# Filler matmuls on the TensorEngine in the waits of the sample attention and merge phases

A Trainium2 kernel in raw Bass, reviewed for correctness before it was run.

## The reference

~~~python
import jax, jax.numpy as jnp
from jax import lax
import numpy as np
D_MODEL = 1024
BATCH = 1
SEQ = 512
DEPTH = 1
DEC_BATCH = 8
DEC_SEQ = 4
PAST_LEN = 256
PAGE_SIZE = 128
PLE_DIM = 256
D_FF = 2816
GLA_HEADS = 4
GLA_DK = 64
GLA_DV = 128
GLA_RANK = 16
GLA_GATE_TEMP = 16.0
GLA_CHUNK = 64
SB_HEADS = 8
SB_DH = 64
SB_QBLOCK = 128
SB_BIAS_INIT = -8.0
EPS = 1e-6
GLA_QK_W = GLA_HEADS * GLA_DK
GLA_V_W = GLA_HEADS * GLA_DV
SB_W = SB_HEADS * SB_DH
MIX_WIDTH = GLA_V_W + SB_W
IN_SIZES = (GLA_QK_W, GLA_QK_W, GLA_V_W, GLA_V_W, GLA_RANK, SB_W, SB_W, SB_W)
IN_WIDTH = 2 * GLA_QK_W + 2 * GLA_V_W + GLA_RANK + 3 * SB_W
kernel_name = 'hymba_gla_stickbreak_macaron_decoder_step'
def rmsnorm(x, w):
    xf = x.astype(jnp.float32)
    y = xf * lax.rsqrt(jnp.mean(xf * xf, axis=-1, keepdims=True) + EPS) * w.astype(jnp.float32)
    return y.astype(x.dtype)
def swiglu(h, w_in, w_out):
    gu = h @ w_in
    g, u = jnp.split(gu, 2, axis=-1)
    return (jax.nn.silu(g) * u) @ w_out
def project(h, w_in, gate_w, gate_b):
    B, T, _ = h.shape
    z = h @ w_in
    parts = []
    off = 0
    for s in IN_SIZES:
        parts.append(z[..., off:off + s])
        off += s
    gq, gk, gv, gg, glr, sq, sk, sv = parts
    gq = gq.astype(jnp.float32).reshape(B, T, GLA_HEADS, GLA_DK) * GLA_DK ** -0.5
    gk = gk.astype(jnp.float32).reshape(B, T, GLA_HEADS, GLA_DK)
    gv = gv.astype(jnp.float32).reshape(B, T, GLA_HEADS, GLA_DV)
    la = jax.nn.log_sigmoid((glr @ gate_w + gate_b).astype(jnp.float32)) / GLA_GATE_TEMP
    la = la.reshape(B, T, GLA_HEADS, GLA_DK)
    sq = sq.reshape(B, T, SB_HEADS, SB_DH)
    sk = sk.reshape(B, T, SB_HEADS, SB_DH)
    sv = sv.reshape(B, T, SB_HEADS, SB_DH)
    return gq, gk, gv, gg, la, sq, sk, sv
def gla_chunk_step(S, chunk):
    q, k, v, la = chunk
    C = q.shape[1]
    b = jnp.cumsum(la, axis=1)
    causal = jnp.tril(jnp.ones((C, C), dtype=bool))
    diff = b[:, :, None] - b[:, None, :]
    decay = jnp.exp(jnp.where(causal[None, :, :, None, None], diff, -jnp.inf))
    att = jnp.einsum('bthd,bshd,btshd->bhts', q, k, decay)
    o = (jnp.einsum('bhts,bshv->bthv', att, v)
         + jnp.einsum('bthd,bhdv->bthv', q * jnp.exp(b), S))
    b_last = b[:, -1]
    S_new = (jnp.exp(b_last)[..., None] * S
             + jnp.einsum('bshd,bshv->bhdv', k * jnp.exp(b_last[:, None] - b), v))
    return S_new, o
def gla_prompt(q, k, v, la):
    B, T = q.shape[0], q.shape[1]
    n = T // GLA_CHUNK
    def to_chunks(a):
        return a.reshape((B, n, GLA_CHUNK) + a.shape[2:]).swapaxes(0, 1)
    S0 = jnp.zeros((B, GLA_HEADS, GLA_DK, GLA_DV), jnp.float32)
    S, o = lax.scan(gla_chunk_step, S0, (to_chunks(q), to_chunks(k), to_chunks(v), to_chunks(la)))
    o = o.swapaxes(0, 1).reshape(B, T, GLA_HEADS, GLA_DV)
    return o, S
def sb_attend(q, k, v, q_pos, k_pos, bias):
    z = (jnp.einsum('bqhd,bkhd->bhqk', q.astype(jnp.float32), k.astype(jnp.float32)) * SB_DH ** -0.5
         + bias.astype(jnp.float32)[None, :, None, None])
    valid = (k_pos[None, :] < q_pos[:, None])[None, None]
    log_stay = jnp.where(valid, jax.nn.log_sigmoid(-z), 0.0)
    after = lax.cumsum(log_stay, axis=3, reverse=True) - log_stay
    w = jnp.where(valid, jnp.exp(jax.nn.log_sigmoid(z) + after), 0.0)
    return jnp.einsum('bhqk,bkhd->bqhd', w, v.astype(jnp.float32))
def sb_prompt(q, k, v, bias):
    B, T = q.shape[0], q.shape[1]
    nb = T // SB_QBLOCK
    qb = q.reshape(B, nb, SB_QBLOCK, SB_HEADS, SB_DH).swapaxes(0, 1)
    qpos = jnp.arange(T).reshape(nb, SB_QBLOCK)
    kpos = jnp.arange(T)
    o = lax.map(lambda a: sb_attend(a[0], k, v, a[1], kpos, bias), (qb, qpos))
    return o.swapaxes(0, 1).reshape(B, T, SB_HEADS, SB_DH)
def sb_sample(q, k, v, pool_k, pool_v, page_table, bias):
    Bd, Tn = q.shape[0], q.shape[1]
    past_k = pool_k[page_table].reshape(Bd, -1, SB_HEADS, SB_DH)
    past_v = pool_v[page_table].reshape(Bd, -1, SB_HEADS, SB_DH)
    past_len = past_k.shape[1]
    k_all = jnp.concatenate([past_k, k.astype(past_k.dtype)], axis=1)
    v_all = jnp.concatenate([past_v, v.astype(past_v.dtype)], axis=1)
    q_pos = past_len + jnp.arange(Tn)
    k_pos = jnp.arange(past_len + Tn)
    return sb_attend(q, k_all, v_all, q_pos, k_pos, bias)
def merge(o_gla, g_out, o_sb, gla_norm, sb_norm, w_out, dtype):
    B, T = o_gla.shape[0], o_gla.shape[1]
    a = rmsnorm(o_gla, gla_norm).reshape(B, T, GLA_V_W) * jax.nn.silu(g_out.astype(jnp.float32))
    s = rmsnorm(o_sb, sb_norm).reshape(B, T, SB_W)
    m = jnp.concatenate([a, s], axis=-1).astype(dtype)
    return m @ w_out
def layer(x, p, lp, mix_fn):
    x = x + 0.5 * rmsnorm(swiglu(rmsnorm(x, lp['f1_pre']), lp['f1_in'], lp['f1_out']), lp['f1_post'])
    h = rmsnorm(x, lp['mix_pre'])
    gq, gk, gv, gg, la, sq, sk, sv = project(h, lp['w_in'], lp['gate_w'], lp['gate_b'])
    o_gla, o_sb, new_state = mix_fn(gq, gk, gv, la, sq, sk, sv)
    m = merge(o_gla, gg, o_sb, lp['gla_norm'], lp['sb_norm'], lp['w_out'], x.dtype)
    x = x + rmsnorm(m, lp['mix_post'])
    x = x + 0.5 * rmsnorm(swiglu(rmsnorm(x, lp['f2_pre']), lp['f2_in'], lp['f2_out']), lp['f2_post'])
    gate = jax.nn.sigmoid(rmsnorm(x, lp['ple_pre']) @ lp['ple_w_gate'])
    e = p.astype(x.dtype) @ lp['ple_w_up']
    x = x + rmsnorm(gate * e, lp['ple_post'])
    return x, new_state
def setup_inputs(seed: int = 0) -> dict:
    key = jax.random.key(seed)
    ks = jax.random.split(key, 40)
    n_pages = PAST_LEN // PAGE_SIZE
    used = DEC_BATCH * n_pages
    n_pool = used + used // 4
    def nrm(k, shape, scale=1.0):
        return jax.random.normal(k, shape, jnp.float32) * scale
    def gain(k, n):
        return 1.0 + nrm(k, (DEPTH, n), 0.05)
    page_table = jax.random.permutation(ks[0], n_pool)[:used].reshape(DEC_BATCH, n_pages).astype(jnp.int32)
    return {
        'x_prompt': nrm(ks[1], (BATCH, SEQ, D_MODEL)),
        'x_sample': nrm(ks[2], (DEC_BATCH, DEC_SEQ, D_MODEL)),
        'cache_sb_k': nrm(ks[3], (DEPTH, n_pool, PAGE_SIZE, SB_HEADS, SB_DH)),
        'cache_sb_v': nrm(ks[4], (DEPTH, n_pool, PAGE_SIZE, SB_HEADS, SB_DH)),
        'state_gla': nrm(ks[5], (DEPTH, DEC_BATCH, GLA_HEADS, GLA_DK, GLA_DV)),
        'page_table': page_table,
        'p_prompt': nrm(ks[6], (DEPTH, BATCH, SEQ, PLE_DIM)),
        'p_sample': nrm(ks[7], (DEPTH, DEC_BATCH, DEC_SEQ, PLE_DIM)),
        'f1_pre': gain(ks[8], D_MODEL),
        'f1_in': nrm(ks[9], (DEPTH, D_MODEL, 2 * D_FF), D_MODEL ** -0.5),
        'f1_out': nrm(ks[10], (DEPTH, D_FF, D_MODEL), D_FF ** -0.5),
        'f1_post': gain(ks[11], D_MODEL),
        'mix_pre': gain(ks[12], D_MODEL),
        'w_in': nrm(ks[13], (DEPTH, D_MODEL, IN_WIDTH), D_MODEL ** -0.5),
        'gate_w': nrm(ks[14], (DEPTH, GLA_RANK, GLA_QK_W), GLA_RANK ** -0.5),
        'gate_b': nrm(ks[15], (DEPTH, GLA_QK_W), 0.1),
        'gla_norm': gain(ks[16], GLA_DV),
        'sb_norm': gain(ks[17], SB_DH),
        'sb_bias': SB_BIAS_INIT + nrm(ks[28], (DEPTH, SB_HEADS), 0.1),
        'w_out': nrm(ks[18], (DEPTH, MIX_WIDTH, D_MODEL), MIX_WIDTH ** -0.5),
        'mix_post': gain(ks[19], D_MODEL),
        'f2_pre': gain(ks[20], D_MODEL),
        'f2_in': nrm(ks[21], (DEPTH, D_MODEL, 2 * D_FF), D_MODEL ** -0.5),
        'f2_out': nrm(ks[22], (DEPTH, D_FF, D_MODEL), D_FF ** -0.5),
        'f2_post': gain(ks[23], D_MODEL),
        'ple_pre': gain(ks[24], D_MODEL),
        'ple_w_gate': nrm(ks[25], (DEPTH, D_MODEL, D_MODEL), D_MODEL ** -0.5),
        'ple_w_up': nrm(ks[26], (DEPTH, PLE_DIM, D_MODEL), PLE_DIM ** -0.5),
        'ple_post': gain(ks[27], D_MODEL),
    }
def reference(x_prompt, x_sample, cache_sb_k, cache_sb_v, state_gla, page_table, p_prompt, p_sample,
              f1_pre, f1_in, f1_out, f1_post, mix_pre, w_in, gate_w, gate_b, gla_norm, sb_norm, sb_bias,
              w_out, mix_post, f2_pre, f2_in, f2_out, f2_post, ple_pre, ple_w_gate, ple_w_up, ple_post):
    xp, xs = x_prompt, x_sample
    pk_list, pv_list, ps_list, sk_list, sv_list, ss_list = [], [], [], [], [], []
    for l in range(DEPTH):
        lp = {
            'f1_pre': f1_pre[l], 'f1_in': f1_in[l], 'f1_out': f1_out[l], 'f1_post': f1_post[l],
            'mix_pre': mix_pre[l], 'w_in': w_in[l], 'gate_w': gate_w[l], 'gate_b': gate_b[l],
            'gla_norm': gla_norm[l], 'sb_norm': sb_norm[l], 'w_out': w_out[l], 'mix_post': mix_post[l],
            'f2_pre': f2_pre[l], 'f2_in': f2_in[l], 'f2_out': f2_out[l], 'f2_post': f2_post[l],
            'ple_pre': ple_pre[l], 'ple_w_gate': ple_w_gate[l], 'ple_w_up': ple_w_up[l],
            'ple_post': ple_post[l],
        }
        bias_l = sb_bias[l]
        def mix_prompt(gq, gk, gv, la, sq, sk, sv, bias_l=bias_l):
            o_gla, S = gla_prompt(gq, gk, gv, la)
            o_sb = sb_prompt(sq, sk, sv, bias_l)
            return o_gla, o_sb, (sk, sv, S)
        def mix_sample(gq, gk, gv, la, sq, sk, sv, l=l, bias_l=bias_l):
            S, o_gla = gla_chunk_step(state_gla[l].astype(jnp.float32), (gq, gk, gv, la))
            o_sb = sb_sample(sq, sk, sv, cache_sb_k[l], cache_sb_v[l], page_table, bias_l)
            return o_gla, o_sb, (sk, sv, S)
        xp, (pk, pv, ps) = layer(xp, p_prompt[l], lp, mix_prompt)
        xs, (sk_, sv_, ss) = layer(xs, p_sample[l], lp, mix_sample)
        pk_list.append(pk); pv_list.append(pv); ps_list.append(ps)
        sk_list.append(sk_); sv_list.append(sv_); ss_list.append(ss)
    return (xp, xs, jnp.stack(pk_list), jnp.stack(pv_list), jnp.stack(ps_list),
            jnp.stack(sk_list), jnp.stack(sv_list), jnp.stack(ss_list))
_drawn_inputs = setup_inputs
def setup_inputs(seed=0):
    import zlib
    import numpy as np
    out = dict(_drawn_inputs(seed))
    spreads = {}
    factors = {'gla_norm': 3.476,
     'sb_bias': 8.0,
     'f2_pre': 2.957,
     'f2_post': 4.226,
     'ple_pre': 19.1,
     'ple_post': 3.482}
    for name, (base, spread) in spreads.items():
        noise = np.random.default_rng([zlib.crc32(name.encode()), seed]).standard_normal(out[name].shape)
        drawn = base * np.exp(spread * noise) if base else spread * noise
        out[name] = __import__('jax').numpy.asarray(drawn.astype(out[name].dtype))
    for name, factor in factors.items():
        out[name] = (out[name] * factor).astype(out[name].dtype)
    return out
~~~

## The kernel before

This version passed the check below.

Parts that the change does not touch are left out, as marked.

~~~python
from contextlib import ExitStack
import concourse.bass as bass
from concourse import mybir
F32 = mybir.dt.float32
F32R = mybir.dt.float32r
I32 = mybir.dt.int32
U32 = mybir.dt.uint32
ALU = mybir.AluOpType
ACT = mybir.ActivationFunctionType
P = 128
D_MODEL = 1024
SEQ = 512
DEC_BATCH = 8
DEC_SEQ = 4
N_SAMPLE = DEC_BATCH * DEC_SEQ
T = SEQ + N_SAMPLE
HALF = T // 2
KD = D_MODEL // P
D_FF = 2816
N_PAGES = 2
PLE_DIM = 256
GLA_HEADS, GLA_DK, GLA_DV, GLA_RANK = 4, 64, 128, 16
SB_HEADS, SB_DH = 8, 64
EPS = 1e-6
MASKED = -1e30
F_TILES = D_FF // P
GROUPS = (12, 10)
G_MAX = max(GROUPS)
SLOT = 8 * 256
LEVELS = 7
CH = 128
N_CH = SEQ // CH
VEC = {"f1_pre": 0, "f1_post": 8, "mix_pre": 16, "mix_post": 24, "f2_pre": 32, "f2_post": 40,
       "ple_pre": 48, "ple_post": 56, "gate_b": 64, "gla_norm": 66, "sb_norm": 67}
N_VEC = 68
GQ, GK, GG, SQ, SK, SV, GV = 0, 2, 4, 8, 12, 16, 20
REST = 20
REST_TILE = [GV + n if n < 4 else n for n in range(REST)]
W_REST_COLS = [512 + n * P for n in range(4)] + [1024 + n * P for n in range(4)] + [1552 + n * P for n in range(12)]
GLR_COL = 1536
# ... lines 41 to 59 left out
def plan():
    at, w, t = {}, 0, 0
    parts = []
    for name in ("f1", "f2"):
# ... lines 64 to 70 left out
    for name, n_w, n_t in parts:
        at[name] = (w, t)
        w, t = w + n_w, t + n_t
    at["end"] = (w, t)
    return at
def flat(ap):
    return ap.rearrange("p a t -> p (a t)")
def build(nc, a, o):
    at = plan()
    widths = []
    for name in ("f1", "f2"):
# ... lines 82 to 85 left out
    widths += [SLOT] * 5
    n_w = at["end"][0]
    assert len(widths) == n_w
    ctx = ExitStack()
    with ctx:
        def sb(name, shape, dt=F32, where=ctx):
            return where.enter_context(nc.sbuf_tensor(name, shape, dt))
        def sem(name):
            return ctx.enter_context(nc.semaphore(name))
        PS = ctx.enter_context(nc.psum_tensor("PS", [P, 8, 512], F32))
# ... lines 96 to 98 left out
        with nc.sbuf_tensor("w_hi", [P, 2, SLOT], F32R) as w_hi, nc.sbuf_tensor("w_lo", [P, 2, SLOT], F32R) as w_lo:
# ... lines 100 to 125 left out
        with nc.sbuf_tensor("p_hi", [P, 2, T], F32R) as p_hi, nc.sbuf_tensor("p_lo", [P, 2, T], F32R) as p_lo:
            pass
        with nc.sbuf_tensor("w_extra", [P, 3 * 1280], F32R) as w_extra:
            pass
        extra = sb("extra", [P, 3 * 1280])
        with nc.sbuf_tensor("a_hi", [P, KD, T], F32R) as a_hi, nc.sbuf_tensor("a_lo", [P, KD, T], F32R) as a_lo:
# ... lines 132 to 139 left out
        with nc.sbuf_tensor("h_hi", [P, G_MAX, T], F32R) as h_hi, nc.sbuf_tensor("h_lo", [P, G_MAX, T], F32R) as h_lo:
            pass
        with nc.sbuf_tensor("proj", [P, 24, 2, HALF], F32) as proj:
            pass
        with nc.sbuf_tensor("p_raw", [P, 2, T], F32) as p_raw, nc.sbuf_tensor("e", [P, KD, 2, HALF], F32) as e:
# ... lines 145 to 160 left out
        extra_flat = extra[:]
        spare = [hold_w[:, n, (at["out"][0] + 1) % 2, :] for n in range(2)]
        sb_z = [scratch(dead, 1280 * n, [P, 1280]) for n in range(3)] + [scratch(spare[0], 0, [P, 1280])] + [
            scratch(extra_flat, 1280 * n, [P, 1280]) for n in (1, 2)]
# ... lines 165 to 169 left out
        PAGE_UNIT = [(1, 1), (1, 2), (2, 1), (2, 2), (3, 1), (3, 1), (3, 2), (3, 2)]
        raw_free = raw[:, at["out"][0] % 2, :]
        v_page = [k_nat[:, c] for c in range(N_CH)] + [raw_free[:, c * 512:(c + 1) * 512] for c in range(4)] + [
            spare[1][:, c * 512:(c + 1) * 512] for c in range(4)] + [v_nat[:, c] for c in range(N_CH)]
# ... lines 174 to 182 left out
        o_wide = scratch(dead, 0, [P, 2, 512])
        first_slot, other_slot = at["out"][0] % 2, (at["out"][0] + 1) % 2
        att = [scratch(raw[:, p, :], KD * P, [P, 8, P]) for p in range(2)]
        la_raw = [rstd[:, 1].rearrange("p a t -> p (a t)"), scratch(extra_flat, 0, [P, T])]
# ... lines 187 to 201 left out
        GLA_LEVELS = [(p, li) for p in range(2) for li in range(LEVELS + 1)]
        LEVEL_AFTER = {1: 0}
# ... lines 204 to 225 left out
        vpage_in = [sig[f"vpage_in{n}"] for n in range(16)]
        W0 = {n: v[0] for n, v in at.items()}
        T0 = {n: v[1] for n, v in at.items()}
        SQ_BASE = {0: 0, 1: 8, 3: 15, 5: 21, 7: 28}
        SUMMED = {0: 8, 1: 7, 3: 6, 5: 7, 7: 6}
        A_BASE = [0, 8, 24, 32, 48]
# ... lines 232 to 234 left out
        EDGES = {0: "in", 1: "f2_up0", 2: "gate"}
        LAST = {0: ("f1_down1", KD - 1), 1: ("out", 3), 2: ("f2_down1", KD - 1), 3: ("gate", 3)}
        def slot_pair(w):
            return w_hi[:, w % 2, :], w_lo[:, w % 2, :]
        h_flat = [t_[:].rearrange("p k t -> p (k t)") for t_ in (h_hi, h_lo)]
        PLACED = {W0["in"] + 2: (w_extra[:, 2560:2688], w_extra[:, 2688:2816]),
                  W0["rest"]: (w_extra[:, 0:KD * P], w_extra[:, KD * P:2 * KD * P]),
                  W0["gate"] + 1: (h_flat[1][:, 0:SLOT], h_flat[1][:, SLOT:2 * SLOT]),
                  W0["gate"] + 2: slot_pair(W0["embed"]), W0["gate"] + 3: slot_pair(W0["gate"])}
        for name in ("f1_down1", "f2_down1"):
            PLACED[W0[name] + KD - 1] = tuple(t_[:].rearrange("p k t -> p (k t)")[:, 0:1280] for t_ in (a_hi, a_lo))
        for w in (W0["out"] + 3, W0["f2_up0"] + 2):
            PLACED[w] = (h_flat[0][:, 8 * T:8 * T + SLOT], h_flat[1][:, 8 * T:8 * T + SLOT])
        def placed(name, st):
            w = W0[name] + st.c
            return PLACED[w] if st.i == 0 and w in PLACED else slot_pair(w)
        def half_bank(quad, c, half):
            return PS[:, 4 * quad + 2 * c + half, 0:HALF]
        TAIL = 512 - HALF
# ... lines 254 to 264 left out
        FIRST = [(0, 512, sig["first_in0"]), (512, 1024, sig["first_in1"]), (1024, 2048, sig["first_in2"])]
        block = ctx.enter_context(nc.Block())
        @block.sync
        def _(sp):
            def load(w, slot, parts, wait=True):
                if wait:
                    sp.wait_ge(sig["split_lo"], w - 1)
# ... lines 272 to 289 left out
            def stage(name, n, parts, first=0):
                w0 = W0[name]
                steps(sp, first, n, lambda st: load(w0 + st.n, st.parity(w0), parts(st, st.parity(w0))))
            def pages():
# ... lines 294 to 304 left out
                for n in range(2):
                    w = W0["out"] + n
                    load(w, w % 2, out_parts(Step(n), w % 2), wait=False)
                for j in range(4, DEC_BATCH * N_PAGES):
# ... lines 309 to 311 left out
                for j in range(DEC_BATCH * N_PAGES):
                    if j == 0:
                        full(sp, T0["natural"] + 1)
                    elif j == 4:
                        sp.wait_ge(sig["split_lo"], W0["out"] + 1)
                    elif j == 8:
                        sp.wait_ge(sig["c_full"], SB_HEADS - 1)
# ... lines 319 to 330 left out
            for name in ("f1", "f2"):
# ... lines 332 to 336 left out
                if name == "f1":
                    stage("in", 2, packed(a["w_in"], lambda st: st.n))
                    w = W0["in"] + 2
                    load(w, w % 2, [(raw[:, w % 2, c * 64:(c + 1) * 64], a["w_glr"][:, c * 64:(c + 1) * 64]) for c in range(2)])
                    for n in range(REST):
                        w = W0["rest"] + n
                        load(w, w % 2, [(raw[:, w % 2, c * 512:(c + 1) * 512], a["w_rest"][n][:, c * 512:(c + 1) * 512])
                                        for c in range(2)])
# ... lines 345 to 348 left out
                    stage("out", 4, out_parts, first=2)
            w = W0["embed"]
            load(w, w % 2, [(raw[:, w % 2, k * D_MODEL:(k + 1) * D_MODEL], a["ple_w_up"][:, k, :]) for k in range(2)])
            stage("gate", 4, packed(a["ple_w_gate"], lambda st: st.n))
# ... lines 353 to 364 left out
        def _(pe):
# ... lines 366 to 368 left out
            def open_t(t):
                open_ticket(t, t % 2, t // 2)
            def weights(w):
                pe.wait_ge(sig["split_lo"], w + 1)
            def dense(quad, pair, tiles, n_k, rhs, ready=None, width=P, only=None):
# ... lines 374 to 393 left out
            def first_sum():
                quad = sum_quad[0]
                pe.wait_ge(sig["sq_used"], 8)
                for half in range(2):
                    last = mm(PS[:, 4 * quad + 2 + half, 0:HALF], ones[:], sum_sq[:, half * HALF:(half + 1) * HALF],
                              start=True, stop=True)
                last.then_inc(sig["sum_full"], 1)
            def post_sum(j, half):
# ... lines 402 to 410 left out
            def pre_sum(j, half):
                quad, at_ = sum_quad[j], half * HALF
                pe.wait_ge(sig["pre_ready"], j - 2 + half + 1)
                mm(PS[:, 4 * quad + half, HALF:512], ones[:], sum_sq[:, at_:at_ + TAIL], start=True, stop=True)
                mm(PS[:, 4 * quad + 2 + half, HALF:2 * HALF - TAIL], ones[:], sum_sq[:, at_ + TAIL:at_ + HALF],
                   start=True, stop=True).then_inc(sig["sum_full"], 1)
            def edge_last(b, rhs, n_k, tiles, ready=None):
                name, c = LAST[b]
                st = Step(c)
                t, quad, use = ticket(st, name)
                weights(W0[name] + c)
                open_ticket(t, quad, use)
                for half in range(2):
# ... lines 424 to 431 left out
                    last.then_inc(sig["psum_full" if half else "half_full"], 1)
            def edge_first(b, stage_no, sums=True):
                name = EDGES[b]
                both = [(ticket(Step(c), name), placed(name, Step(c))) for c in range(2)]
                weights(W0[name] + 1)
                for (t, quad, use), pair in both:
                    open_ticket(t, quad, use)
# ... lines 439 to 451 left out
            def edge_second(b, width=P):
                name, st = EDGES[b], Step(2)
                t, quad, use = ticket(st, name)
                tiles = 2 if width == P else 1
                weights(W0[name] + 2)
                for half in range(2):
                    if half:
# ... lines 459 to 464 left out
            def product(name, n, tiles, n_k, rhs, ready=None, first=0, end=None):
                def body(st, ready=None):
                    t, quad, use = ticket(st, name)
                    weights(W0[name] + st.n)
                    open_ticket(t, quad, use)
                    dense(quad, slot_pair(W0[name] + st.c), tiles, n_k, rhs, ready).then_inc(sig["psum_full"], 1)
                if not first:
                    body(Step(0), ready)
                steps(pe, first or 1, end or n, body)
            def first_up(ready):
# ... lines 475 to 479 left out
                t, quad, use = ticket(st, "f1_up0")
                weights(W0["f1_up0"] + 1)
                open_ticket(t, quad, use)
                dense(quad, placed("f1_up0", st), 2, KD, A, only=0)
# ... lines 484 to 486 left out
            A = (a_hi, a_lo)
            H = (h_hi, h_lo)
            def a_tiles(stage_no):
                def ready(k):
                    if stage_no == 0 and k in (0, 2):
                        pe.wait_ge(sig["first_lo"], k // 2 + 1)
                    elif stage_no == 0 and k == KD // 2:
                        weights(0)
                    pe.wait_ge(sig["a_lo_ready"], A_BASE[stage_no] + k + 1)
                return ready
            def h_tiles(first):
                return lambda k: pe.wait_ge(sig["h_lo_ready"], first + k + 1)
            def embed(s_):
                t, slot = embed_ticket(s_), W0["embed"] % 2
                weights(W0["embed"])
                if s_ == 1:
                    pe.wait_ge(sig["sum_free"], 11)
                pe.wait_ge(sig["p_lo_ready"], 1)
                open_t(t)
                for k in range(2):
                    for c in range(2):
                        for n, (wt, act) in enumerate(((w_hi, p_hi), (w_hi, p_lo), (w_lo, p_hi))):
                            for half in range(2):
                                col = k * D_MODEL + (2 * s_ + c) * P
# ... lines 511 to 527 left out
            def rest_tile(n):
                st = Step(n)
                t, quad, use = ticket(st, "rest")
                weights(W0["rest"] + n)
                open_ticket(t, quad, use)
                dense(quad, placed("rest", st), 1, KD, A).then_inc(sig["psum_full"], 1)
            def gate_logits(p):
                t = T0["in"] + 2
                pe.wait_ge(psum_free[t % 2], t // 2 + 1)
                for half in range(2):
                    last = mm(PS[:, 2 + 4 * p + half, 0:HALF], gate_w[:, p * P:(p + 1) * P], glr[:, half],
                              start=True, stop=True)
                last.then_inc(sig["la_full"], 1)
            def values_turned(r):
# ... lines 542 to 563 left out
            def level(g):
# ... lines 565 to 580 left out
                if li <= 2:
                    mm(new_[0], k_[rows_[0], SEQ:T], q_[rows_[0], SEQ:T], start=True,
                       stop=True).then_inc(sig["diag_half"], 1)
                for c in range(N_CH):
                    tok = slice(c * P, (c + 1) * P)
                    for hh, r in enumerate(rows_):
                        last = mm(PS[:, 2 + hh, tok], k_[r, tok], q_[r, tok], start=True, stop=True)
                if li <= 2:
                    pe.wait_ge(sig["diag_half"], 3 * p + li + 1)
                    last = mm(new_[1], k_[rows_[1], SEQ:T], q_[rows_[1], SEQ:T], start=True, stop=True)
                last.then_inc(sig["lev_full"], 1)
            def chunk_states(p):
                pe.wait_ge(sig["klt_out"], p + 1)
                for c in range(N_CH):
                    for hh in range(2):
                        h = 2 * p + hh
                        last = mm(PS[64 * hh:64 * hh + 64, 7, c * P:(c + 1) * P],
                                  kl_nat[:, c, 64 * hh:64 * hh + 64], gv_nat[:, c, h * P:(h + 1) * P],
                                  start=True, stop=True)
                last.then_inc(sig["u_full"], 1)
            def sample_states(p, part):
# ... lines 602 to 606 left out
                for n in range(2):
                    last = mm(PS[:, 7, n * 256:n * 256 + 256], kl_batch[:, 2 * part + n, :],
                              gv_new[:, p * 256:(p + 1) * 256], start=True, stop=True)
                last.then_inc(sig["sn_full"], 1)
            def sample_outs(p):
# ... lines 612 to 624 left out
            def outputs(p):
                pe.wait_ge(sig["att_out"], 2 * (LEVELS + 1))
                pe.wait_ge(sig["state_ready"], N_CH * (p + 1))
                pe.wait_ge(sig["og_out"], 2 * p)
                for hh in range(2):
                    h, r = 2 * p + hh, slice(64 * hh, 64 * hh + 64)
                    for c in range(N_CH):
                        tok = slice(c * P, (c + 1) * P)
                        last = mm(PS[:, 2 + hh, tok], gv_nat[:, c, h * P:(h + 1) * P], att[p][:, N_CH * hh + c, :],
                                  start=True, stop=(c == 0))
                        if c:
                            last = mm(PS[:, 2 + hh, tok], state[p][r, c - 1, :], q_dec[p][r, tok], start=False, stop=True)
                    last.then_inc(sig["og_full"], 1)
            for n in range(REST):
                rest_tile(n)
                if n == 0:
                    gate_logits(0)
                    gate_logits(1)
                if n in LEVEL_AFTER:
                    level(LEVEL_AFTER[n])
                if n in (5, 6, 7):
                    values_turned(n - 5)
                elif n in (8, 14):
                    keys_turned(n // 14)
                elif n in (9, 15):
                    chunk_states(n // 15)
                    sample_outs(n // 15)
                elif 10 <= n <= 13:
                    sample_states(0, n - 10)
                elif n >= 16:
                    sample_states(1, n - 16)
                if n >= 18:
                    outputs(n - 18)
            pe.wait_ge(sig["og_out"], GLA_HEADS)
            pe.wait_ge(sig["sn_out"], 8)
            pe.wait_ge(sig["on_out"], 2)
            t = T0["natural"]
            open_t(t)
            pe.wait_ge(psum_free[(t - 1) % 2], (t - 1) // 2 + 1)
            for c in range(N_CH):
                for f in range(4):
                    last = nc.tensor.transpose(PS[:, 4 * (t % 2) + c, f * P:(f + 1) * P],
                                               flat(proj[:, SV + f])[:, c * P:(c + 1) * P], ident[:])
            last.then_inc(sig["psum_full"], 1)
            t = T0["natural"] + 1
            open_t(t)
            for f in range(4):
                last = nc.tensor.transpose(PS[0:N_SAMPLE, 4 * (t % 2), f * P:(f + 1) * P], flat(proj[:, SV + f])[:, SEQ:T],
                                           ident[:])
            last.then_inc(sig["psum_full"], 1)
            for quad in range(2):
                pe.wait_ge(psum_free[quad], (T0["merge"] + 1 - quad) // 2)
            def prompt_z(p, u):
                n = 3 * p + u
                banks_ = ((0, 1), (2, 7))[n % 2]
                k_, q_ = flat(proj[:, SK + p]), flat(proj[:, SQ + p])
                if n >= 2:
                    pe.wait_ge(sig["z_out"], n - 1)
                if u == 0:
                    blocks = [(j * P, j, j * P, (j + 1) * P) for j in range(4)]
                elif u == 1:
                    blocks = [(0, 0, P, SEQ)]
                else:
                    blocks = [(0, 1, 2 * P, SEQ), (256, 2, 3 * P, SEQ)]
                for col, j, q0, q1 in blocks:
                    for hh in range(2):
                        r = slice(64 * hh, 64 * hh + 64)
                        last = mm(PS[:, banks_[hh], col:col + q1 - q0], k_[r, j * P:(j + 1) * P], q_[r, q0:q1],
                                  start=True, stop=True)
                for at_, b in unit_pages(p, u):
                    last = page_z(b, PS[:, banks_[at_], 384:448])
                last.then_inc(sig["z_full"], 1)
            def page_z(b, out):
                for pg in range(N_PAGES):
                    j = N_PAGES * b + pg
                    pe.wait_ge(page_in[j % 4], 16 * (j // 4 + 1))
                    for p in range(4):
                        col = pg * 32 + p * 8
                        last = mm(out[:, col:col + 8], k_page[:, j % 4, p * P:(p + 1) * P], q_block[:, p, b, :],
                                  start=True, stop=True)
                return last
            def prompt_sums(h):
                s_ = sb_s[h % 2]
                pe.wait_ge(sig["sp_ready"], h + 1)
                pe.wait_ge(sig["d_ready"], h)
                mm(PS[:, 4, :], tri[:], s_[:, 0:512], start=True, stop=True)
                mm(PS[:, 5, 0:384], tri[:], s_[:, 512:896], start=True, stop=False)
                mm(PS[:, 5, 0:384], ones[:], s_[:, 128:512], start=False, stop=False)
                mm(PS[:, 5, 128:384], ones[:], s_[:, 896:1152], start=False, stop=False)
                mm(PS[:, 5, 256:384], ones[:], s_[:, 1152:1280], start=False, stop=True)
                mm(PS[:, 6, 0:384], tri[:], s_[:, 896:1280], start=True, stop=False)
                mm(PS[:, 6, 0:256], ones[:], s_[:, 256:512], start=False, stop=False)
                mm(PS[:, 6, 128:256], ones[:], s_[:, 1152:1280], start=False, stop=False)
                mm(PS[:, 6, 256:384], ones[:], s_[:, 384:512], start=False, stop=True).then_inc(sig["c_full"], 1)
            def prompt_out(p):
                pe.wait_ge(sig["w_ready"], 2 * p + 2)
                pe.wait_ge(sig["o_out"], p)
                off = [512, 896, 1152]
                for j in range(4):
                    for wide in range(2 if j < 3 else 1):
                        for hh in range(2):
                            h = 2 * p + hh
                            out, w_ = PS[64 * hh:64 * hh + 64, 3], sb_z[h % 6]
                            v_ = v_nat[:, j, h * SB_DH:(h + 1) * SB_DH]
                            if wide:
                                n = (3 - j) * P
                                last = mm(out[:, (j + 1) * P:SEQ], v_, w_[:, off[j]:off[j] + n], start=(j == 0), stop=False)
                            else:
                                last = mm(out[:, j * P:(j + 1) * P], v_, w_[:, j * P:(j + 1) * P], start=(j == 0),
                                          stop=(j in (0, 3)))
                last.then_inc(sig["o_full"], 1)
            pairs = SB_HEADS // 2
            for p, u in ((0, 0), (0, 1), (0, 2), (1, 0)):
                prompt_z(p, u)
            pe.wait_ge(sig["setup_new"], 1)
            prompt_z(1, 1)
            for p in range(pairs):
                prompt_sums(2 * p)
                if p + 1 < pairs:
                    prompt_z(p + 1, 2)
                if p:
                    prompt_out(p - 1)
                prompt_sums(2 * p + 1)
                if p + 2 < pairs:
                    prompt_z(p + 2, 0)
                    prompt_z(p + 2, 1)
            prompt_out(pairs - 1)
            n_pages = DEC_BATCH * N_PAGES
            for p in range(4):
                last = mm(PS[0:N_SAMPLE, 7, 0:256].rearrange("p (b k n) -> p k b n", b=DEC_BATCH, k=4)[:, p],
                          flat(proj[:, SK + p])[:, SEQ:T], q_block[:, p], start=True, stop=True)
            last.then_inc(sig["zs_full"], 1)
            pe.wait_ge(sig["d_ready"], SB_HEADS)
            pe.wait_ge(sig["zs_out"], 2)
            pe.wait_ge(sig["sp_ready"], SB_HEADS + 2)
            new = slice(0, N_SAMPLE)
            mm(PS[:, 0, :], tri[:], s_past, start=True, stop=False)
            mm(PS[:, 0, 0:256], ones[:], s_past[:, 256:512], start=False, stop=False)
            mm(PS[:, 0, 0:256], ones[new, :], s_new, start=False, stop=False)
            mm(PS[:, 0, 256:512], ones[new, :], s_new, start=False, stop=True)
            mm(PS[new, 1, 0:256], tri[new, new], s_new, start=True, stop=True).then_inc(sig["c_full"], 1)
            pe.wait_ge(sig["w_ready"], SB_HEADS + 2)
            pe.wait_ge(sig["o_out"], SB_HEADS // 2)
            def batch_cols(w_, b, first=0):
                return w_[:, first + 32 * b:first + 32 * b + 32]
            for g in range(2):
                for b4 in range(4):
                    rows_ = slice(32 * b4, 32 * b4 + 32)
                    mm(PS[rows_, 2 + g, :], batch_cols(w_new, 4 * g + b4), new_nat[:, 1, :], start=True, stop=False,
                       tile_position=(0, 32 * b4))
                for pg in range(N_PAGES):
                    for b4 in range(4):
                        b, rows_ = 4 * g + b4, slice(32 * b4, 32 * b4 + 32)
                        j = N_PAGES * b + pg
                        pe.wait_ge(vpage_in[j], 16)
                        last = mm(PS[rows_, 2 + g, :], batch_cols(w_past, b, 256 * pg), v_page[j], start=False,
                                  stop=(pg == N_PAGES - 1), tile_position=(0, 32 * b4))
                last.then_inc(sig["n_out"], 1)
            for g in range(2):
                pe.wait_ge(sig["wide_out"], g + 1)
                for p in range(4):
                    last = mm(PS[:, 4, p * N_SAMPLE + 16 * g:p * N_SAMPLE + 16 * g + 16], o_wide[:, g, p * P:(p + 1) * P],
                              row_pick[:].rearrange("p b t -> p (b t)"), start=True, stop=True)
            last.then_inc(sig["n_out"], 1)
            pe.wait_ge(sig["so_out"], 1)
            for i in range(KD):
                t = T0["merge"] + i
                open_t(t)
                pe.wait_ge(sig["m_sq"], i + 1)
                for half in range(2):
                    last = mm(PS[:, 4 * (t % 2) + half, 0:HALF], (ones if i < 4 else ones64)[:],
                              sq[:, i % 2, half * HALF:(half + 1) * HALF], start=True, stop=True)
                last.then_inc(sig["psum_full"], 1)
            product("out", 4, 2, KD, A, a_tiles(2), end=3)
            edge_last(1, A, KD, 2)
            edge_first(1, 3)
            edge_second(1)
            product("f2_up0", GROUPS[0], 2, KD, A, first=3)
            ffn("f2", 2, F_TILES)
            for s_ in range(4):
                embed(s_)
            edge_first(2, 4, sums=False)
            edge_second(2)
            edge_last(3, A, KD, 2)
            post_sum(7, 1)
        up_base = {"f1_up0": 0, "f1_up1": GROUPS[0], "f2_up0": F_TILES, "f2_up1": F_TILES + GROUPS[0]}
        h_slot = lambda name: 0
        @block.scalar
        def _(act):
            fn = nc.scalar.activation
            def split_into(pair, nxt, name, width):
                w0 = W0[name]
                slot = nxt.parity(w0)
                act.wait_ge(raw_in[slot], 32 * (nxt.half(w0) + slot))
                fn(pair[0][:, 0:width], raw[:, slot, 0:width], ACT.Copy).then_inc(sig["split_hi"], 1)
            def split(st, name, t):
                nxt = Step(st.c + 1, st.i)
                if t is not None:
                    act.wait_ge(sig["psum_full"], t)
                split_into(slot_pair(W0[name] + nxt.c), nxt, name, widths[W0[name] + nxt.c])
            def split_edge(name, c, t):
                st = Step(c)
                act.wait_ge(sig["psum_full"], t)
                split_into(placed(name, st), st, name, widths[W0[name] + c])
            def norm(j, half=None):
                quad, n = sum_quad[j], 2 * j + (half or 0) if j else 1
                act.wait_ge(sig["sum_full"], n)
                if half is None:
                    r = rstd[:, 0]
                    ins = fn(r, banks(quad, 2, 2), ACT.Ln, bias=eps[:], scale=1.0 / D_MODEL)
                else:
                    r = rstd[:, j % 2, half, :]
                    if j % 2:
                        ins = fn(r, half_bank(quad, 1, half), ACT.Ln, bias=eps[:], scale=1.0 / D_MODEL)
                    else:
                        fn(r[:, 0:TAIL], PS[:, 4 * quad + half, HALF:512], ACT.Ln, bias=eps[:], scale=1.0 / D_MODEL)
                        ins = fn(r[:, TAIL:HALF], PS[:, 4 * quad + 2 + half, HALF:2 * HALF - TAIL], ACT.Ln, bias=eps[:],
                                 scale=1.0 / D_MODEL)
                ins.then_inc(sig["sum_free"], 1)
                act.wait_ge(sig["sum_free"], n)
                fn(r, r, ACT.Exp, scale=-0.5).then_inc(sig["rstd_ready"], 1)
            def square(j, k, src):
                n = SQ_BASE[j] + k
                if n >= 2:
                    act.wait_ge(sig["sq_used"], n - 1)
                fn(sq[:, k % 2, :], src, ACT.Square).then_inc(sig["sq_ready"], 1)
            def edge_squares(b, half):
                j = 2 * b + 1
                name, c = LAST[b]
                t, quad, use = ticket(Step(c), name)
                tok = slice(half * HALF, (half + 1) * HALF)
                if half == 0:
                    act.wait_ge(sig["sq_used"], SQ_BASE[j] + SUMMED[j])
                    act.wait_ge(sig["y_half"], b + 1)
                else:
                    act.wait_ge(psum_free[quad], use + 1)
                if SUMMED[j] == KD - 1:
                    ins = fn(sq[:, 1, tok], y[:, KD - 1, half, :], ACT.Square)
                else:
                    ins = fn(sq[:, :, tok], y[:, KD - 2:KD, half, :], ACT.Square)
                ins.then_inc(sig["edge_sq"], 1)
            def edge(b, name, between=None):
                j, c0 = 2 * b + 1, VEC[name]
                edge_squares(b, 0)
                norm(j, 0)
                edge_squares(b, 1)
                for half in range(2):
                    for k in range(KD):
                        act.wait_ge(sig["x_ready"], 16 * b + 8 * half + k + 1)
                        xt = x[:, k, half, :]
                        fn(a_hi[:, k, half * HALF:(half + 1) * HALF], xt, ACT.Copy,
                           scale=vec[:, c0 + k:c0 + k + 1]).then_inc(sig["a_hi_ready"], 1)
                        fn(y[:, k, half, :], xt, ACT.Square).then_inc(sig["pre_sq"], 1)
                        if half == 0 and k == (0 if between else 1):
                            norm(j, 1)
                        elif half == 1 and k == 4:
                            norm(j + 1, 0)
                        if between and half == 0:
                            between(k)
            def stage(name, n, body, first=0, end=None):
                def one(st):
                    t, quad, use = ticket(st, name)
                    split(st, name, t)
                    body(st, t, quad, use)
                if not first:
                    one(Step(0))
                    first = 1
                if end is None:
                    steps(act, first, n - 1, one)
                    one(Step(n - 1))
                else:
                    steps(act, first, end, one)
            def up(name):
                base = up_base[name]
                h0 = base % F_TILES
                def body(st, t, quad, use):
                    n = base + st.n
                    act.wait_ge(sig["g_ready"], n + 1)
                    fn(gs, gs, ACT.Silu).then_inc(sig["silu_ready"], 1)
                    act.wait_ge(sig["h_raw"], n + 1)
                    fn(h_hi[:, bass.ds(st.n, 1), :].rearrange("p a t -> p (a t)"), flat(us),
                       ACT.Copy).then_inc(sig["h_hi_ready"], 1)
                return body
            def down0(st, t, quad, use):
                full(act, t)
                act.wait_ge(sig["sq_used"], 8)
                fn(y[:, bass.ds(st.n, 1)].rearrange("p k a t -> p (k a) t"), banks(quad, 0, 2),
                   ACT.Copy).then_inc(psum_free[quad], 1)
            def down1(j):
                def body(st, t, quad, use):
                    act.wait_ge(psum_free[quad], use + 1)
                    n = SQ_BASE[j] + st.n
                    act.wait_ge(sig["sq_used"], n - 1)
# ... lines 918 to 940 left out
            for k in range(KD):
# ... lines 942 to 944 left out
                if k < 3:
                    c0, c1, landed = FIRST[k]
                    act.wait_ge(landed, 16)
                    fn(w_hi[:, 0, c0:c1], raw[:, 0, c0:c1], ACT.Copy).then_inc(sig["first_hi" if k < 2 else "split_hi"], 1)
                fn(flat(y[:, k]), flat(x[:, k]), ACT.Square).then_inc(sig["sq_ready"], 1)
            split(Step(0), "f1_up0", None)
# ... lines 951 to 1037 left out
            def log_part(n, s_):
# ... lines 1039 to 1041 left out
                fn(s_, s_, ACT.Ln, bias=1.0).then_inc(sig["soft_log"], 1)
            def weight(n, w_):
                act.wait_ge(sig["d_ready"], n + 1)
                fn(w_, w_, ACT.Exp).then_inc(sig["w_ready"], 1)
            pairs = SB_HEADS // 2
            for u in range(3):
# ... lines 1048 to 1152 left out
        def _(dve):
            v = nc.vector
            def split_into(pair, nxt, name, width):
                w0 = W0[name]
                slot = nxt.parity(w0)
                dve.wait_ge(sig["split_hi"], w0 + nxt.n + 1)
                v.tensor_tensor(pair[1][:, 0:width], raw[:, slot, 0:width], pair[0][:, 0:width].bitcast(F32),
                                ALU.subtract).then_inc(sig["split_lo"], 1)
            def split(st, name):
                nxt = Step(st.c + 1, st.i)
                split_into(slot_pair(W0[name] + nxt.c), nxt, name, widths[W0[name] + nxt.c])
            def split_edge(name, c):
                st = Step(c)
                split_into(placed(name, st), st, name, widths[W0[name] + c])
            def input_tile(k, name):
                c = VEC[name] + k
# ... lines 1169 to 1296 left out
            for k in range(KD):
                input_tile(k, "f1_pre")
                if k < 3:
                    c0, c1, _ = FIRST[k]
                    dve.wait_ge(sig["first_hi" if k < 2 else "split_hi"], k + 1 if k < 2 else 1)
                    v.tensor_tensor(w_lo[:, 0, c0:c1], raw[:, 0, c0:c1], w_hi[:, 0, c0:c1].bitcast(F32),
                                    ALU.subtract).then_inc(sig["first_lo" if k < 2 else "split_lo"], 1)
            split(Step(0), "f1_up0")
# ... lines 1305 to 1801 left out
_OUTS = [(P, KD, T), None, (P, 4, T), (1, 1, SEQ, SB_HEADS, SB_DH), (1, 1, GLA_HEADS, GLA_DK, GLA_DV),
         (1, DEC_BATCH, DEC_SEQ, SB_HEADS, SB_DH), (1, DEC_BATCH, GLA_HEADS, GLA_DK, GLA_DV)]
def kernel(**inputs):
# ... lines 1805 to 1827 left out
    data["vec"] = np.concatenate([per_partition(i[n][0]) for n in names + ("gate_b",)] + [
        per_partition(i["gla_norm"][0]), per_partition(np.tile(i["sb_norm"][0], 2))], axis=1)
# ... lines 1830 to 1837 left out
    for name, v in data.items():
        v = np.ascontiguousarray(v)
        arrays[f"in_{name}"] = v
        ins[name] = nc.dram_tensor(f"in_{name}", v.shape, mybir.dt.from_np(v.dtype), kind="ExternalInput").ap()
    outs = {n: nc.dram_tensor(f"out_{n}", s, F32, kind="ExternalOutput").ap() for n, s in enumerate(_OUTS) if s}
# ... lines 1843 to 1851 left out
~~~

## The change

The change keeps the PE array busy while it would otherwise wait on the other engines at the end of stick-breaking attention and during the merge norms, so that its clock is still at the full rate when the `out` product starts. A helper `unread(n)` issues `n` matmuls whose result nobody uses, into `PS[:, 5, 0:HALF]`. Its operands are the `out` weights that are already split in `w_hi`. Bursts of 28, 12, 4, 6 and 14 are placed in front of the waits where the PE idles.

~~~diff
--- before.py
+++ after.py
@@ -748,22 +748,29 @@
                 if p + 2 < pairs:
                     prompt_z(p + 2, 0)
                     prompt_z(p + 2, 1)
             prompt_out(pairs - 1)
+            def unread(n):
+                w_ = w_hi[:, at["out"][0] % 2, :]
+                for _ in range(n):
+                    mm(PS[:, 5, 0:HALF], w_[:, 0:P], w_[:, P:P + HALF], start=True, stop=True)
             n_pages = DEC_BATCH * N_PAGES
             for p in range(4):
                 last = mm(PS[0:N_SAMPLE, 7, 0:256].rearrange("p (b k n) -> p k b n", b=DEC_BATCH, k=4)[:, p],
                           flat(proj[:, SK + p])[:, SEQ:T], q_block[:, p], start=True, stop=True)
             last.then_inc(sig["zs_full"], 1)
             pe.wait_ge(sig["d_ready"], SB_HEADS)
             pe.wait_ge(sig["zs_out"], 2)
+            weights(W0["out"])
+            unread(28)
             pe.wait_ge(sig["sp_ready"], SB_HEADS + 2)
             new = slice(0, N_SAMPLE)
             mm(PS[:, 0, :], tri[:], s_past, start=True, stop=False)
             mm(PS[:, 0, 0:256], ones[:], s_past[:, 256:512], start=False, stop=False)
             mm(PS[:, 0, 0:256], ones[new, :], s_new, start=False, stop=False)
             mm(PS[:, 0, 256:512], ones[new, :], s_new, start=False, stop=True)
             mm(PS[new, 1, 0:256], tri[new, new], s_new, start=True, stop=True).then_inc(sig["c_full"], 1)
+            unread(12)
             pe.wait_ge(sig["w_ready"], SB_HEADS + 2)
             pe.wait_ge(sig["o_out"], SB_HEADS // 2)
             def batch_cols(w_, b, first=0):
                 return w_[:, first + 32 * b:first + 32 * b + 32]
@@ -780,16 +787,20 @@
                         last = mm(PS[rows_, 2 + g, :], batch_cols(w_past, b, 256 * pg), v_page[j], start=False,
                                   stop=(pg == N_PAGES - 1), tile_position=(0, 32 * b4))
                 last.then_inc(sig["n_out"], 1)
             for g in range(2):
+                if g == 0:
+                    unread(4)
                 pe.wait_ge(sig["wide_out"], g + 1)
                 for p in range(4):
                     last = mm(PS[:, 4, p * N_SAMPLE + 16 * g:p * N_SAMPLE + 16 * g + 16], o_wide[:, g, p * P:(p + 1) * P],
                               row_pick[:].rearrange("p b t -> p (b t)"), start=True, stop=True)
             last.then_inc(sig["n_out"], 1)
             pe.wait_ge(sig["so_out"], 1)
             for i in range(KD):
                 t = T0["merge"] + i
+                if i < 7:
+                    unread(6 if i == 0 else 14)
                 open_t(t)
                 pe.wait_ge(sig["m_sq"], i + 1)
                 for half in range(2):
                     last = mm(PS[:, 4 * (t % 2) + half, 0:HALF], (ones if i < 4 else ones64)[:],
~~~

## The check

The check is the build for the chip, then a run in the instruction-level simulator with its race detector on. The run must end, and the outputs must be finite and agree with the reference within bounds. The ways it can end:

A. it passes
B. a data race: two accesses to the same memory (SBUF, PSUM or DRAM) that nothing orders, a PSUM bank conflict among them
C. a semaphore race: a wait that different increments can meet, or an increment or clear that is not ordered with a wait and can change what the wait sees
D. deadlock or hang: instructions wait on each other for ever, whether the build finds the cycle, the simulator stops, or the run times out
E. NaN or inf turns up in an output or on the way
F. wrong values: finite, but they differ from the reference by more than the check allows
G. a read of memory that was never written or still holds another tile's data, or an access out of bounds
H. the build refuses the kernel: no space, an operand or instruction that the hardware rules do not allow, or a check of the builder such as low-precision accumulation
I. the chip stops the program with an error

## The review, before the run

The change adds one reader of `w_hi` and one writer of PSUM bank 5. It adds one wait and no increments.

**`w_hi` operand.** `w_hi[:, at["out"][0] % 2, :]` is the slot of the first `out` weight.
- `weights(W0["out"])` waits for `split_lo >= W0["out"] + 1`. DVE's subtraction itself waits on `split_hi`, so both halves are written by then.
- The attention scratch uses the other parity: `spare` takes `(at["out"][0] + 1) % 2`. `raw_free` is in `raw`, not in `w_hi`.
- The slot is next overwritten by the split of `out` tile 2. That waits for `psum_full` from `out` product 0, which follows every `unread` in PE order. Safe.
- Columns `0:P` and `P:P + HALF` (128 to 400) lie inside the slot. The output is 272 fp32 columns in one bank. Legal.

**Deadlock through the new wait.** SP already waits for the same `split_lo` value before V page 4, ahead of its wait for `c_full` 7. The split therefore appears to come early and not to depend on the sample sums. The ACT code is not shown, so a small risk stays.

**Bank 5 before the merge.**
- Its last real writers are the `prompt_sums` matmuls. `pe.wait_ge(sig["d_ready"], SB_HEADS)` stands before `unread(28)`, and `prompt_sums` uses the same semaphore as its licence to overwrite banks 4 to 6. Safe.
- The sample sums use banks 0 and 1, the logits bank 7, the page outputs banks 2 and 3, and the gather bank 4. None is bank 5, so the bursts of 28, 12 and 4, and the 6 before merge tile 0, touch a free bank.

**Bank 5 inside the merge loop.** This place deserves the least trust.
- The real output is `PS[:, 4 * (t % 2) + half, 0:HALF]`. For odd `t` that is banks 4 and 5, and half 1 occupies exactly `PS[:, 5, 0:HALF]`, the same bank and columns that `unread` writes.
- `t` advances by one per tile, so four of the eight merge tiles use bank 5 whatever the parity of `T0["merge"]`.
- With an even base, tile 1 writes its half-1 sum of squares to bank 5 and raises `psum_full`. PE then enters `i = 2` and runs `unread(14)` before `open_t(t)` and before the `m_sq` wait.
- Nothing between the two makes PE wait for the consumer of tile 1. Even `open_t(t)` at `i = 2` concerns quad 0. The wait that frees quad 1 is `open_t` at `i = 3`, one tile later.
- With an odd base the same happens to tile 0 at `i = 1`.
- The condition `i < 7` leaves at least three such collisions: after tiles 1, 3 and 5, or after tiles 0, 2, 4 and 6.

The consumer on another engine is released by `psum_full` and has to read banks 4 and 5 of that tile. PE begins 14 writes over bank 5 at the same moment, each with `start=True`. That is an unordered write against a read of the same bytes. It is also a PSUM bank conflict, which the Trainium skill's PSUM page describes as an error that the hardware does not arbitrate. Values would suffer too, since the norm would read a product of weights in place of its sum. The race detector should report the unordered pair before any output is compared.

**Semaphores.** `unread` raises nothing, so all existing counts (`n_out`, `c_full`, `psum_full`) are unchanged.

**Uninitialised reads and numerics.** The operand is written and finite, and the filler products outside the merge loop are never consumed.

Chances: A 3%, B 88%, C 1%, D 2%, E 1%, F 4%, G 0.5%, H 0.3%, I 0.2%.

Forecast: B.

## The result

The version produced NaN or inf.

~~~text
NonfiniteError: dt.float32@PS_set+2048:[[4096, 128], [512, 2], [1, 272]]_acted has 17095 nan elements, 24.550494025735293%
~~~

## The repair

A later version passed the same check. Against the failing version:

~~~diff
--- before.py
+++ after.py
@@ -746,19 +746,19 @@
                     prompt_out(p - 1)
                 prompt_sums(2 * p + 1)
                 if p + 2 < pairs:
                     prompt_z(p + 2, 0)
                     prompt_z(p + 2, 1)
             prompt_out(pairs - 1)
             def unread(n):
                 w_ = w_hi[:, at["out"][0] % 2, :]
                 for _ in range(n):
-                    mm(PS[:, 5, 0:HALF], w_[:, 0:P], w_[:, P:P + HALF], start=True, stop=True)
+                    mm(PS[:, 6, 0:HALF], w_[:, 0:P], w_[:, P:P + HALF], start=True, stop=True)
             n_pages = DEC_BATCH * N_PAGES
             for p in range(4):
                 last = mm(PS[0:N_SAMPLE, 7, 0:256].rearrange("p (b k n) -> p k b n", b=DEC_BATCH, k=4)[:, p],
                           flat(proj[:, SK + p])[:, SEQ:T], q_block[:, p], start=True, stop=True)
             last.then_inc(sig["zs_full"], 1)
             pe.wait_ge(sig["d_ready"], SB_HEADS)
             pe.wait_ge(sig["zs_out"], 2)
             weights(W0["out"])
             unread(28)
~~~

## Why

**What the message names.** `PS` has eight banks of 512 fp32 per partition. Offset 2048 is therefore the start of bank 4. The pattern `[[4096, 128], [512, 2], [1, 272]]` covers 128 partitions, two adjacent banks and 272 columns, so it is banks 4 and 5, columns `0:HALF`. That is the output of a merge tile on quad 1: `PS[:, 4 * (t % 2) + half, 0:HALF]` with `t` odd. The suffix `_acted` fits a ScalarE activation reading that pair.

**What overwrites it.** The helper writes `mm(PS[:, 5, 0:HALF], w_[:, 0:P], w_[:, P:P + HALF], start=True, stop=True)`. Those are exactly the bytes of half 1 of every quad 1 merge tile. Since `t` is `T0["merge"] + i`, every second trip uses that quad.

- With an even base, trip `i = 1` writes banks 4 and 5 and raises `psum_full`. PE then enters `i = 2` and issues `unread(14)` before `open_t(t)`. The same follows trips 3 and 5.
- With an odd base, the quad 1 trips are 0, 2, 4 and 6. Fillers directly follow trips 0, 2 and 4; trip 7 has none.

Nothing between `last.then_inc(sig["psum_full"], 1)` and the next trip's fillers makes PE wait for the reader. `open_t` and the `m_sq` wait come after the fillers. The first filler with `start=True` replaces the sum of squares.

**Why NaN, and why this many.** The printed `norm` takes `ACT.Ln` of a PSUM sum with an `eps` bias. A sum of squares is never negative, so that is safe. A product of one block of weights with another has either sign, and the logarithm of a negative number is NaN.

The two banks hold 128 × 2 × 272 = 69632 elements, and one bank's share is 34816. The count 17095 is 24.55 % of both and 49.1 % of one. That is what a wholly overwritten bank 5 of mixed signs, beside an intact bank 4, would give.

**The repair.** Its one changed line moves the filler output to `PS[:, 6, 0:HALF]`. The merge loop writes only banks 0, 1, 4 and 5. The sample phase shown uses banks 0 to 4 and 7.

Bank 6 was last written by `prompt_sums`, and `pe.wait_ge(sig["d_ready"], SB_HEADS)` stands before the first burst. In the PE code shown, any later write to bank 6 comes after the merge loop, so PE issues it after the last filler.

Filler and reader no longer share bytes or a bank. The repair therefore removes the cause instead of quieting the check, and the version with it passed. The burst sizes, the `weights(W0["out"])` wait and the `w_hi` operand are unchanged, so none of them was at fault.

**Not settled.** The merge norm on ScalarE is among the lines left out, so `Ln` there is inferred from `norm` and from the NaN share. The parity of `T0["merge"]`, and so the tile that failed first, is not printed. Whether the race detector would also have reported this pair is not shown: the run stopped on the NaN.

## On a chip

The fault would do harm on a chip too: by the code, PE may overwrite the sum before ScalarE has read it, and the norm is then wrong or NaN depending on timing. The Trainium skill's PSUM page adds that a TensorE write and a ScalarE read in one bank and quadrant at the same time raise `PSUM_COLLISION` and mostly return wrong data. No chip run is shown.

## The review in hindsight

The review named the cause: the line, the bank, the trips and the missing wait. It chose B where the result is E.

The step that went wrong is "The race detector should report the unordered pair before any output is compared." It weighed the detector only against a comparison at the end of the run. It did not ask what the first consumer would do with the bad value.

It had already written that "the norm would read a product of weights in place of its sum", and stopped one step short. The printed `norm` takes `ACT.Ln` of its sum. Weight products are negative about half the time, so a consumer of that kind makes NaN at once. E was given 1 %.

A smaller slip is "or after tiles 0, 2, 4 and 6". With an odd base, tile 6 is followed by `i = 7`, which `if i < 7` excludes, so only three bursts directly follow a quad 1 tile.

## What to carry to other kernels

Before adding matmuls whose result nobody reads, list every bank that any engine writes or reads between the first and the last of them, and every bank that holds data still to be read after them, including the banks that a loop reaches through an expression such as `4 * (t % 2) + half`. A bank that is free before a loop may be in use inside it.

When an unordered overwrite is found, follow the wrong value into its first consumer. A logarithm turns a value of the wrong sign into NaN, and here a NaN was the first failure reported.

The share of NaN elements is evidence: about half of one bank points to values of mixed sign.
